# A change to a kernel

A Trainium2 kernel in Tile. Each change is traced through the code before it is run; then its result is given, and at the end why.

## The inputs

From the reference program:

~~~python
D_MODEL = 1024
BATCH = 1
SEQ = 256
DEPTH = 1
HEAD_DIM = 64
GRID_W = 64
NA_HEADS = 8
NA_KH_MAX = 8
NA_KW = 16
NA_QCB = NA_KW
NA_SPAN = 2 * NA_KW
SW_HEADS = 8
SW_KV_HEADS = 2
SW_WINDOW = 128
SW_BLOCK = 128
T5_BUCKETS = 32
T5_MAX_DIST = 128
FFN_HIDDEN = -(-8 * D_MODEL // (3 * 256)) * 256
A_W = NA_HEADS * HEAD_DIM
B_QW = SW_HEADS * HEAD_DIM
B_KVW = SW_KV_HEADS * HEAD_DIM
IN_WIDTHS = [A_W, A_W, A_W, B_QW, B_KVW, B_KVW, D_MODEL, D_MODEL]
IN_WIDTH = sum(IN_WIDTHS)
IN_SPLITS = list(np.cumsum(IN_WIDTHS)[:-1])
RMS_EPS = 1e-6
NEG_INF = -1e30
CHUNK = 64
MIX_WIDTH = D_MODEL
RET_WIDTH = MIX_WIDTH // 2
RWKV_WIDTH = MIX_WIDTH - RET_WIDTH
RET_HEADS = 4
RET_HEAD_DIM = RET_WIDTH // RET_HEADS
RWKV_HEAD_DIM = 64
RWKV_HEADS = RWKV_WIDTH // RWKV_HEAD_DIM
DECAY_LORA = 64
AAA_LORA = 64
GATE_LORA = 128
RWKV_COLS = 3 * RWKV_WIDTH + DECAY_LORA + AAA_LORA + GATE_LORA
IN_COLS = 4 * RET_WIDTH + RWKV_COLS
N_GROUPS = 4
EXPERTS_PER_GROUP = 8
TOP_K = 2
def setup_inputs(seed=0):
    out = dict(first_inputs(seed))
    for name, value in second_inputs(seed + 1).items():
        if name != "x":
            out[name + "_2"] = value
    return out
def setup_inputs(seed=0):
    import zlib
    import numpy as np
    out = dict(_drawn_inputs(seed))
    spreads = {}
    factors = {'q_norm_a': 3.502,
     'k_norm_a': 3.23,
     'q_norm_b': 4.144,
     'k_norm_b': 4.974,
     'sink_b': 6.514,
     't5_table': 3.097,
     'ret_gn_gain_2': 3.738,
     'rwkv_k_k_2': 3.939,
     'rwkv_gn_gain_2': 7.001,
     'norm2_gain_2': 2.877,
     'b_route_group_2': 8.0,
     'b_route_expert_2': 3.577,
     'final_norm_gain_2': 2.852}
    for name, (base, spread) in spreads.items():
        noise = np.random.default_rng([zlib.crc32(name.encode()), seed]).standard_normal(out[name].shape)
        drawn = base * np.exp(spread * noise) if base else spread * noise
        out[name] = __import__('jax').numpy.asarray(drawn.astype(out[name].dtype))
    for name, factor in factors.items():
        out[name] = (out[name] * factor).astype(out[name].dtype)
    return out
~~~

## The kernel

This version passes the check below. Parts that the changes do not touch are left out, as marked.

~~~python
import math
from contextlib import ExitStack
import numpy as np
import concourse.bass as bass
import concourse.tile as tile
from concourse import mybir
from concourse._compat import with_exitstack
from concourse.masks import make_identity
F32 = mybir.dt.float32
F32R = mybir.dt.float32r
I32 = mybir.dt.int32
AF = mybir.ActivationFunctionType
ALU = mybir.AluOpType
AX = mybir.AxisListType
PSUM = bass.MemoryType.PSUM
DRAM = bass.MemoryType.DRAM
D, T, TT, KC = 1024, 256, 2, 8
H = 8
FF = 2816
U1 = 1024
# ... lines 21 to 27 stand in the diff
def dense_plan():
    plan = []
    def tok(name, nk, c0, n, size):
        m = size // n
        plan.extend((name, k, min(m, nk - k), c0, n) for k in range(0, nk, m))
    def feat(name, nk, c0, n, size):
        w = size // nk
        plan.extend((name, 0, nk, c, w) for c in range(c0, c0 + n, w))
    for c0 in (0, 512, 1024, 1536):
# ... lines 37 to 39 left out
    for c0 in (0, 512):
        for b in "ab":
            feat("w_branch_" + b, 4, c0, 512, U1)
    for c0 in (0, 512):
        tok("w_out", 8, c0, 512, U1)
    for c0 in range(0, FF, 256):
        for w in ("w_gate", "w_up"):
            feat(w, 8, c0, 256, U1)
    for c0 in (0, 512):
        tok("w_down", 22, c0, 512, U1)
    for c0, n in ((3584, 256), (2560, 512), (3072, 512), (2048, 512)):
        feat("w_in_2", 8, c0, n, 1024)
    for c0 in range(0, 2048, 512):
        tok("w_in_2", 8, c0, 512, 1024)
    plan.extend(("w_out_2", k, 2, c0, 512) for k4 in (0, 4) for c0 in (0, 512) for k in (k4, k4 + 2))
    return plan
def constants():
# ... lines 57 to 67 left out
    half = np.arange(64, dtype=np.float32)
    inv = np.float32(10000.0) ** (-half / np.float32(64))
# ... lines 70 to 85 left out
    upto, before = same & (s <= t), same & (s < t)
# ... lines 87 to 90 left out
    for ch in range(4):
        cols.append(np.arange(H)[None, :] == 2 * ch + p[:, None] // 64)
# ... lines 93 to 107 left out
def model(ctx: ExitStack, tc: tile.TileContext, a: dict, out: bass.AP):
    nc = tc.nc
    V, S, G, PE, SP = nc.vector, nc.scalar, nc.gpsimd, nc.tensor, nc.sync
    def pool(name, bufs=1, st=ctx, **k):
        return st.enter_context(tc.tile_pool(name=name, bufs=bufs, reuse_waits="tile", **k))
# ... lines 113 to 115 left out
    dn = ExitStack()
    xt_p = pool("xt", 1, dn)
    xw = pool("xw", 2, dn)
    pst = ExitStack()
# ... lines 120 to 122 left out
    def acc():
        return ps.tile([128, 512], F32, name="acc", bufs=4)
# ... lines 125 to 131 left out
    G.memset(mhalf, -0.5)
    ones = cp.tile([128, 128], F32, name="ones")
    nc.gpsimd.memset(ones, 1.0)
    def row_bcast(ap, n, name, p=cp):
        t = p.tile([128, n], F32, name=name)
        SP.dma_start(t, bass.AP(tensor=ap.tensor, offset=ap.offset, ap=[[0, 128], [1, n]]))
        return t
    def rsqrt(ss, n, scale, eps, name, op=ALU.add):
        v = sm.tile([128, n], F32, name=name + "v", bufs=2)
        V.tensor_scalar(v, ss, scale, eps, op0=ALU.mult, op1=op)
        return newton(v, n, name)
    def newton(v, n, name):
        y = sm.tile([128, n], F32, name=name + "y", bufs=2)
        z = sm.tile([128, 16], F32, name="rsz", bufs=2)[:, :n]
        V.tensor_scalar(z.bitcast(I32), v.bitcast(I32), 1, None, op0=ALU.logical_shift_right)
        V.tensor_scalar(y.bitcast(I32), z.bitcast(I32), -1.0, float(0x5F3759DF), op0=ALU.mult, op1=ALU.add)
        for _ in range(3):
# ... lines 149 to 156 left out
    class Weights:
        def __init__(self, st, name, size, raw, parts):
            self.size, self.count, self.engines, self.between, self.loaded = size, 0, [(S, V)], [], {}
# ... lines 160 to 162 left out
        def load(self, *key):
            if key not in self.loaded:
                n = key[2] * key[4]
                r = self.loaded[key] = self.raw.tile([128, self.size], F32, name="raw")[:, :n]
                self.newest = SP.dma_start(r, bass.AP(tensor=a["dense"].tensor, offset=a["dense"].offset + where[key], ap=[[n, 128], [1, n]]))
            return self.loaded[key]
        def block(self, *key):
            _, _, nk, _, n = key
            r = self.load(*key)
# ... lines 172 to 174 left out
            self.last = split(r, h, l, *self.engines[self.count % len(self.engines)])
            if self.between:
                self.between.pop(0)()
            return h.rearrange("p (k c) -> p k c", k=nk), l.rearrange("p (k c) -> p k c", k=nk)
        def token_major(self, name, nk, c0, n, xh, xl):
            o = [acc(), acc()]
            step = self.size // n
            for k0 in range(0, nk, step):
                m = min(step, nk - k0)
                h, l = self.block(name, k0, m, c0, n)
                for t in range(TT):
                    ts = slice(t * 128, t * 128 + 128)
                    for k in range(m):
                        for i, (x_, w_) in enumerate(((xh, h), (xh, l), (xl, h))):
                            PE.matmul(o[t][:, :n], x_[:, k0 + k, ts], w_[:, k],
                                      start=(k0 + k == 0 and i == 0), stop=(k0 + k == nk - 1 and i == 2))
            return o
        def feature_major(self, name, nk, c0, n, xh, xl):
            step = self.size // nk
            for c in range(c0, c0 + n, step):
                h, l = self.block(name, 0, nk, c, step)
                for j in range(step // 128):
                    f = (c - c0) // 128 + j
                    if f % 2 == 0:
                        o = acc()
                    v = o[:, (f % 2) * T:(f % 2 + 1) * T]
                    js = slice(j * 128, j * 128 + 128)
                    for k in range(nk):
                        for i, (x_, w_) in enumerate(((xh, h), (xl, h), (xh, l))):
                            PE.matmul(v, w_[:, k, js], x_[:, k], start=(k == 0 and i == 0), stop=(k == nk - 1 and i == 2))
                    if f % 2:
                        yield f - 1, o.rearrange("p (j q) -> p j q", j=2)
    def split(src, hi, lo, first=S, second=V):
        if first is S:
            S.activation(hi, src, AF.Copy)
        else:
            first.tensor_copy(hi, src)
        return second.tensor_tensor(lo, src, hi.bitcast(F32), op=ALU.subtract)
    ce = cp.tile([128, 204], F32, name="moe_consts")
    desc4, desc32, slot = ce[:, 0:4], ce[:, 4:36], ce[:, 36:68]
    tri_e, own, neg4 = ce[:, 68:196], ce[:, 196:200], ce[:, 200:204]
    wr = xt_p.tile([128, KC, 36], F32, name="w_route")
    br = xt_p.tile([128, 36], F32, name="b_route")
# ... lines 218 to 221 left out
    class Normed:
        def __init__(self, i, whole=None, keep=None):
            self.gain = gains[:, i * KC:(i + 1) * KC]
            self.whole, self.keep = whole, keep
            if whole is None:
                self.xh = xt_p.tile([128, KC, T], F32R, name="xh")
                self.xl = xt_p.tile([128, KC, T], F32R, name="xl")
            self.ss = sm.tile([128, TT, 2], F32, name="ss", bufs=2)
        def part(self, t, g):
            ts, ks = slice(t * 128, t * 128 + 128), slice(4 * g, 4 * g + 4)
            p = tps()
            for k in range(4):
                PE.transpose(p[:, k * 128:k * 128 + 128], x[:, t, (4 * g + k) * 128:(4 * g + k + 1) * 128], ident)
            if self.keep is not None:
                z = self.keep[:, ks, ts]
            else:
# ... lines 238 to 244 stand in the diff
        def factors(self, rows=True):
            v = sm.tile([128, TT], F32, name="nrv", bufs=2)
            V.scalar_tensor_tensor(v, self.ss[:, :, 0], 1e-6, self.ss[:, :, 1], op0=ALU.add, op1=ALU.add)
            if not rows:
                self.rs = sm.tile([128, TT], F32, name="nry", bufs=2)
                G.tensor_tensor(self.rs, v, mhalf.to_broadcast([128, TT]), op=ALU.pow)
                return
            self.rs = newton(v, TT, "nr")
            self.rb = xw.tile([128, T], F32, name="rb", bufs=1)
# ... lines 254 to 258 left out
            S.activation(self.rb, p[:, :T], AF.Copy)
        def times_rows(self, z, o):
            V.tensor_tensor(z, o, self.rb[:, None, :].to_broadcast([128, 2, T]), op=ALU.mult)
    x = xp.tile([128, TT, D], F32, name="x")
    gains = cp.tile([128, 5 * KC + 4], F32, name="gains")
    wt = Weights(dn, "w", 1024, RAW, PARTS)
    for t in range(TT):
# ... lines 266 to 270 left out
        if t == 0:
            wt.load(*dense_plan()[0])
    hg = gains[:, 5 * KC:]
    b1 = ExitStack()
# ... lines 275 to 280 left out
    nm = Normed(0)
    for t in range(TT):
        for g in range(2):
            nm.part(t, g)
            if t + g == 0:
                made = nm.made
    xh, xl = nm.xh, nm.xl
    V.tensor_scalar(hg[:, 0:1], hg[:, 0:1], 0.125, None, op0=ALU.mult)
    V.tensor_scalar(hg[:, 2:3], hg[:, 2:3], 0.125, None, op0=ALU.mult)
    sink = row_bcast(a["sink_b"], H, "sink")
    mask = cp.tile([128, 64], F32, name="na_mask")
    SP.dma_start(mask, a["na_mask"])
    def head_norm_rows(o, nh, name, swap=False):
        ss = sm.tile([128, TT, nh], F32, name="hss", bufs=2)
        qs = []
        for t in range(TT):
            sq = w2k([128, nh, 64], "sq", 0)
            q = aw.tile([128, nh, 64], F32, name="qn", tag="qn" if nh == H else "qn2", bufs=2)
            o3 = o[t][:, :nh * 64].rearrange("p (h d) -> p h d", d=64)
            f = nm.rs[:, t:t + 1]
# ... lines 301 to 309 left out
        for t in range(TT):
            V.tensor_tensor(qs[t], qs[t], rs[:, t * nh:(t + 1) * nh, None].to_broadcast([128, nh, 64]), op=ALU.mult)
        return qs
    qTa = q8([128, H, T], F32, "qTa")
    qTb = q8([128, H, T], F32, "qTb")
# ... lines 315 to 318 left out
    for s in range(2):
        z = slice((1 - s) * 64, (1 - s) * 64 + 64)
        G.memset(qTa[z, s::2, :], 0.0)
        G.memset(qTb[z, s * 4:s * 4 + 4, :], 0.0)
    def q_rows(c0, pairs):
        return head_norm_rows(wt.token_major("w_in", KC, c0, 512, xh, xl), H, "q", pairs)
    def q_side(qs, qT, gcol, pairs):
        for t, q in enumerate(qs):
# ... lines 327 to 334 left out
    bias_a = at.tile([128, TT, H, T], F32, name="bias_a")
    bias_b = at.tile([128, H, 384], F32, name="bias_b")
# ... lines 337 to 340 left out
    hot, tmask, trow = (aw.tile([128, 512], F32, name="t5", tag="sc", bufs=4) for _ in range(3))
    tab = at.tile([128, H], F32, name="t5_tab")
# ... lines 343 to 346 left out
    def t5_operands():
        G.memset(tab, 0.0)
        SP.dma_start(tab[:32], a["t5_table"])
        SP.dma_start(hot, a["t5_hot"])
        SP.dma_start(tmask[:H], bass.AP(tensor=a["t5_mask"].tensor, offset=a["t5_mask"].offset, ap=[[0, 8], [1, 512]]))
    def read_bias_a(t):
# ... lines 353 to 356 left out
        for r in range(0, 32, 8):
            G.tensor_tensor(rows[:, r:r + 8], bass.AP(tensor=st.tensor, offset=st.offset + 31 * r, ap=[st.ap[0], [31, 8], [1, 64]]),
                            mask[:, None, :].to_broadcast([128, 8, 64]), op=ALU.add)
    def write_row_b():
        p = sps()
        PE.matmul(p[:H], tab, hot, start=True, stop=True)
        V.tensor_tensor(trow[:H], p[:H], tmask[:H], op=ALU.add)
        SP.dma_start(row_b, trow[:H])
# ... lines 365 to 368 left out
    def k_rows():
        return head_norm_rows(wt.token_major("w_in", KC, 512, 512, xh, xl), H, "k")
    def k_side(qs):
        for t, q in enumerate(qs):
# ... lines 373 to 376 left out
    def project_va():
        o = wt.token_major("w_in", KC, 1024, 512, xh, xl)
        for t in range(TT):
            S.activation(va[:, t], o[t], AF.Copy, scale=nm.rs[:, t:t + 1])
    def kv_rows():
        o = wt.token_major("w_in", KC, 2048, 256, xh, xl)
        for t in range(TT):
            S.activation(vb[:, t], o[t][:, 128:256], AF.Copy, scale=nm.rs[:, t:t + 1])
        return head_norm_rows(o, 2, "kb")
    def kb_side(qs):
        for t, q in enumerate(qs):
# ... lines 388 to 429 left out
    def gather_values(b, j):
        po = acc()
        for i, sc in enumerate(pend.pop((b, j))):
            values(b, 2 * j + i, sc, po)
        split(po[:, :T], oT[b][0][:, j, :], oT[b][1][:, j, :])
    sg = {}
    def gate(b, c0, e):
        if b not in sg:
            sg[b] = at.tile([128, KC, T], F32, name=f"sg_{b}")
        for f, o in wt.feature_major("w_in", KC, c0 + e * 128, 256, xh, xl):
            nm.times_rows(sg[b][:, e:e + 2, :], o)
            S.activation(sg[b][:, e:e + 2, :], sg[b][:, e:e + 2, :], AF.Sigmoid)
    nothing = lambda: None
    wt.between = [nothing, nm.factors, t5_operands, nothing, nothing, write_rows_a, nothing, write_row_b, nothing,
                  lambda: read_bias_a(0), nothing, lambda: read_bias_a(1), nothing, write_rows_b, nothing, read_bias_b,
                  router_operands]
    with tc.issue_after(made.ins):
        o = wt.token_major("w_in", KC, 0, 512, xh, xl)
    qs = head_norm_rows(o, H, "q")
# ... lines 449 to 457 left out
    wt.engines = [(S, V), (V, G)]
    fill = [lambda b=b, c0=c0, e=e: gate(b, c0, e) for b, c0 in (("a", 2304), ("b", 3328)) for e in range(0, KC, 2)]
    pairs = [(b, j) for b in "ab" for j in range(4)]
    for i, f in enumerate(fill):
# ... lines 462 to 469 left out
    wt.engines = [(S, V), (S, G)]
    yh = q8([128, KC, T], F32R, "yh")
    yl = q8([128, KC, T], F32R, "yl")
    for g in range(2):
        for (f, oa), (_, ob) in zip(*(wt.feature_major("w_branch_" + b, 4, g * 512, 512, *oT[b]) for b in "ab")):
# ... lines 475 to 478 left out
            G.tensor_tensor(ya, ya, yb, op=ALU.add)
            split(ya, yh[:, e:e + 2, :], yl[:, e:e + 2, :])
    def add_rows(w, nk, xh, xl, then):
        for g in range(2):
            o = wt.token_major(w, nk, g * 512, 512, xh, xl)
# ... lines 484 to 487 left out
    nm = Normed(1)
    wt.engines = [(S, V)]
    add_rows("w_out", KC, yh, yl, nm.part)
    wt.engines = [(S, V), (S, G)]
    b1.close()
# ... lines 493 to 495 left out
        return rings[turn % RING].tile([128, 4096], F32, name="mw")
# ... lines 497 to 502 left out
    loads = [(w, q, j) for q in range(8) for w in (w_g, w_u, w_d) for j in range(4) if q < 7 or w is not w_d]
# ... lines 504 to 506 left out
    def more_rings(n, st=ctx):
        for _ in range(n):
            rings.append(pool(f"ring{len(rings)}", 1, st, side="right"))
        prefetch()
    fs = ExitStack()
    fp = pool("ffn", 1, fs)
    fw = pool("ffw", 2, fs)
    nm.factors()
# ... lines 515 to 517 left out
    def first_gate_up():
        o = acc(), acc()
        for j in range(2):
            blocks = [wt.block(w, 0, KC, j * 128, 128) for w in ("w_gate", "w_up")]
            for k0 in (0, 4):
                for z, (h, l) in zip(o, blocks):
                    for k in range(k0, k0 + 4):
                        for i, (x_, w_) in enumerate(((nm.xh, h), (nm.xl, h), (nm.xh, l))):
                            PE.matmul(z[:, j * T:(j + 1) * T], w_[:, k], x_[:, k], start=(k == 0 and i == 0), stop=(k == KC - 1 and i == 2))
        return [z.rearrange("p (j q) -> p j q", j=2) for z in o]
    for f in range(0, NF, 2):
        if f:
            (_, og), = wt.feature_major("w_gate", KC, f * 128, 256, nm.xh, nm.xl)
            (_, ou), = wt.feature_major("w_up", KC, f * 128, 256, nm.xh, nm.xl)
        else:
            og, ou = first_gate_up()
            more_rings(RINGS[0])
        sl = fw.tile([128, 2, T], F32, name="sl")
        up = fw.tile([128, 2, T], F32, name="up")
        nm.times_rows(sl, og)
        S.activation(sl, sl, AF.Silu)
        nm.times_rows(up, ou)
        G.tensor_tensor(sl, up, sl, op=ALU.mult)
        split(sl, uh[:, f:f + 2, :], ul[:, f:f + 2, :])
    wt.engines = [(S, V), (S, G)]
    xs = ExitStack()
    x32 = pool("x32", 1, xs, side="right").tile([128, KC, T], F32, name="x32")
    nm = Normed(2, keep=x32)
# ... lines 546 to 554 stand in the diff
    mw = pool("mixw", 2, m1)
    RW = 2048
    def r4(shape, name):
        p = later if name in ("ag", "pin", "pex", "kf", "az1", "uv1", "rr", "sc1", "bkt1", "yi") else \
            sooner if name in ("dec", "pinv", "u", "sq", "az0", "uv0", "sc0", "bkt0") else mr
        return p.tile(shape, F32, name=name, tag="r4", bufs=4 if p is mr else None)
    def w2(shape, name):
        return mp.tile(shape, F32, name=name, tag="w2", bufs=4)
# ... lines 563 to 565 left out
    emask = cm[:, 384:448]
    sel = cm[:, 448:480].rearrange("p (c h) -> p c h", c=4)
    selT = cm[:, 480:992].rearrange("p (c f) -> p c f", c=4)
    bmask, eye = cm[:, 992:996], cm[:, 996:1252]
    vrow = ma.tile([30, 128], F32, name="vrow")
    SP.dma_start(vrow, a["vecs"])
    p = tps()
    PE.transpose(p[:, :30], vrow, ident[:30, :30])
# ... lines 574 to 579 stand in the diff
    G.memset(ups[0:64, 1], 0.0)
    SP.dma_start(ups[0:64, 0], a["rwkv_w_up_2"][0])
    SP.dma_start(ups[64:128, 1], a["rwkv_a_up_2"][0])
    SP.dma_start(gup, a["rwkv_g_up_2"][0])
    w0 = w2([128, 512], "w0")
    SP.dma_start(w0, bass.AP(tensor=a["rwkv_w0_2"].tensor, offset=a["rwkv_w0_2"].offset, ap=[[0, 128], [1, 512]]))
# ... lines 586 to 602 stand in the diff
    lora, vf = r4([128, 2, T], "lora"), r4([128, 4, T], "vf")
    ka1 = ma.tile([128, 4], F32, name="ka1")
    omu = ma.tile([128, 14], F32, name="omu")
    V.tensor_scalar(omu, mu, -1.0, 1.0, op0=ALU.mult, op1=ALU.add)
    em = ma.tile([128, 4, 4, 64], F32, name="em")
    V.tensor_scalar(ka1, ka_g, -1.0, 1.0, op0=ALU.mult, op1=ALU.add)
    shifted(lora, RW + 1536, 2, 12)
    S.activation(lora[0:64, 0], lora[0:64, 0], AF.Tanh)
# ... lines 611 to 621 left out
    gg = mp.tile([128, TT, 512], F32, name="gg")
    for t in range(TT):
        o = sps()
        PE.matmul(o, lora[:, 1, t * 128:(t + 1) * 128], gup, start=True, stop=True)
        S.activation(gg[:, t], o, AF.Copy)
# ... lines 627 to 638 left out
    pend = mp.tile([128, 4, 4], F32, name="pend")
    V.tensor_copy(pend, pin[:, :, 63::64])
    o = sps()
    for t in range(TT):
        for c in range(4):
            PE.matmul(o[:, t * H:(t + 1) * H], sq[:, c, t * 128:(t + 1) * 128], sel[:, c], start=(c == 0), stop=(c == 3))
    kd = rsqrt(o[:, :TT * H], TT * H, 1.0, 1e-24, "kn", ALU.max)
    az = {t: r4([128, 4, 2, 128], f"az{t}") for t in (1, 0)}
    bk = ma.tile([128, 4, 4, 128], F32, name="bk")
    ch = lambda z, s: z.rearrange("p c (j q) -> p c j q", q=64)[:, :, s::2]
    half = lambda s: slice(s * 64, s * 64 + 64)
# ... lines 650 to 659 stand in the diff
        PE.transpose(p[:H, t * 128:(t + 1) * 128], kd[:, t * H:(t + 1) * H], ident)
    S.activation(kn, p[:H, :T], AF.Copy)
    for c2 in range(2):
        o = sps()
        for j in range(2):
            PE.matmul(o[:, j * T:(j + 1) * T], selT[:H, 2 * c2 + j], kn, start=True, stop=True)
        V.tensor_tensor(u[:, 2 * c2:2 * c2 + 2], u[:, 2 * c2:2 * c2 + 2], o.rearrange("p (j q) -> p j q", j=2), op=ALU.mult)
    for t in range(TT):
        ts = slice(t * 128, t * 128 + 128)
        V.scalar_tensor_tensor(az[t][:, :, 0], u[:, :, ts], -1.0, pex[:, :, ts], op0=ALU.mult, op1=ALU.mult)
    V.tensor_tensor(u, u, ag, op=ALU.mult)
    for s in range(2):
        V.tensor_tensor(bk[:, :, s::2, half(s)], ch(kf, s), ch(pinv, s), op=ALU.mult)
    for s in range(2):
        V.tensor_tensor(bk[:, :, s::2, half(1 - s)], ch(u, s), ch(pinv, s), op=ALU.mult)
    rf = r4([128, 4, T], "rf")
    shifted(rf, RW, 4, 0)
    uv = {}
    for t in range(TT):
        uv[t] = r4([128, 2, 512], f"uv{t}")
        G.memset(uv[t], 0.0)
# ... lines 681 to 683 left out
        for s in range(2):
            S.activation(uv[t][half(s), s], p[half(s)], AF.Copy)
# ... lines 686 to 692 left out
    ret_g = row_bcast(a["ret_gn_gain_2"], 512, "ret_g", mr)
    rw = mr.tile([128, 4, 384], F32, name="ret_w")
    SP.dma_start(rw, a["ret_w"])
    def rotate(c0):
        o = wt.token_major("w_in_2", KC, c0, 512, xh, xl)
        ys = []
        for t in range(TT):
            cs, sn = rope[:, t, 0], rope[:, t, 1]
            z = w2([128, 4, 128], "rz")
            y = w2([128, 4, 128], "ry")
            o3, f = o[t].rearrange("p (h d) -> p h d", h=4), nm.rs[:, t:t + 1]
            for i in range(2):
                V.scalar_tensor_tensor(z[:, :, i * 64:(i + 1) * 64], o3[:, :, (1 - i) * 64:(2 - i) * 64], f,
                                       sn[:, None, i * 64:(i + 1) * 64].to_broadcast([128, 4, 64]), op0=ALU.mult, op1=ALU.mult)
            V.scalar_tensor_tensor(y, o3, f, cs[:, None, :].to_broadcast([128, 4, 128]), op0=ALU.mult, op1=ALU.mult)
# ... lines 708 to 716 left out
    def project_values():
        o = wt.token_major("w_in_2", KC, 1024, 512, xh, xl)
        for t in range(TT):
            S.activation(rv[:, t], o[t], AF.Copy, scale=nm.rs[:, t:t + 1])
    def project_gate():
        o = wt.token_major("w_in_2", KC, 1536, 512, xh, xl)
        for t in range(TT):
            S.activation(rg[:, t], o[t], AF.Silu, scale=nm.rs[:, t:t + 1])
            G.tensor_tensor(rg[:, t], rg[:, t], ret_g, op=ALU.mult)
    rq_rows = rotate(0)
    bonus = mp.tile([128, TT, H], F32, name="bonus")
    for t in range(TT):
        o = sps()
        for c in range(4):
            PE.matmul(o[:, :H], rf[:, c, t * 128:(t + 1) * 128], sel[:, c], start=(c == 0), stop=(c == 3))
        V.tensor_copy(bonus[:, t], o[:, :H])
# ... lines 733 to 735 left out
    for t in range(TT):
        sc[t] = r4([128, 2, H, 64], f"sc{t}")
    for t in range(TT):
        am = {}
        for s in range(2):
            b, o = half(1 - s), (acc(), acc())
            for j in range(4):
                for g in range(2):
                    PE.matmul(o[g][:, j * 128:(j + 1) * 128].rearrange("p (k q) -> p k q", k=2), bk[half(g), j, 2 * t + s],
                              az[t][half(g), j, :, half(s)], start=True, stop=True)
            for g in range(2):
                o3 = o[g].rearrange("p (j q) -> p j q", j=4)
                am[s, g] = mw.tile([128, 4, 64], F32, name="am", bufs=4)
                V.tensor_tensor(am[s, g], o3[:, :, 0:64], smask[:, None, 0:64].to_broadcast([128, 4, 64]), op=ALU.mult)
                V.tensor_tensor(sc[t][:, s, g::2], o3[:, :, 64:128], smask[:, None, 64:128].to_broadcast([128, 4, 64]), op=ALU.mult)
                SP.dma_start(lt_d[2 * t + g, :, 1 - s, :4096].rearrange("j (p q) -> p j q", q=64), am[s, g][b])
                G.tensor_tensor(em[b, 2 * t + g], am[s, g][b], emask[b, None, :].to_broadcast([64, 4, 64]), op=ALU.mult)
# ... lines 753 to 758 left out
        for g in range(2):
            om = sps()
            for s in range(2):
                for j in range(4):
                    h = 2 * j + g
                    PE.matmul(om[half(1 - s), j * 64:(j + 1) * 64], am[s, g][:, j], uv[t][:, s, h * 64:(h + 1) * 64], start=True, stop=True)
# ... lines 765 to 768 left out
    xb = mw.tile([128, 2, 16, 16], F32, name="xb", bufs=1)
    tb = mw.tile([128, 256], F32, name="tb", bufs=1)
    x_d = dram.tile([2, 128, 256], F32, name="x_d")
    SP.dma_start(lb, bass.AP(tensor=lt_d.tensor, offset=lt_d.offset, ap=[[1040, 128], [64, 16], [1, 16]]))
    x0 = xb[:, 0]
    V.tensor_copy(x0, eye.rearrange("p (i j) -> p i j", i=16))
    for s in range(15):
        n, m = 15 - s, s + 1
# ... lines 777 to 783 stand in the diff
        for k in range(2):
            SP.dma_start(xc[:, k], bass.AP(tensor=x_d.tensor, offset=x_d.offset + k * 32768, ap=[[16, 128], [2048, 16], [1, 16]]))
    rk_rows = rotate(512)
    rk = r4([128, 4, T], "rk")
    rv, rg = r4([128, TT, 512], "rv"), r4([128, TT, 512], "rg")
    def after_load(f):
        def later_on():
# ... lines 791 to 799 stand in the diff
        p = tps()
        for k in range(4):
            PE.transpose(p[:, k * 128:(k + 1) * 128], y[:, k * 128:(k + 1) * 128], ident)
        ts = slice(t * 128, t * 128 + 128)
        split(p.rearrange("p (k q) -> p k q", k=4), mixh[:, k0:k0 + 4, ts], mixl[:, k0:k0 + 4, ts])
    ro, rs_ = [], {}
    def ret_scores(h):
        o = sps()
        PE.matmul(o[:, :T], rk[:, h, :128], rq[:, h, :], start=True, stop=True)
        PE.matmul(o[:, T:T + 128], rk[:, h, 128:], rq[:, h, 128:], start=True, stop=True)
        z = rs_[h] = w2([128, 512], "rs")
        V.tensor_tensor(z[:, :T], o[:, :T], rw[:, h, :T], op=ALU.mult)
        V.tensor_tensor(z[:, T:T + 128], o[:, T:T + 128], rw[:, h, T:], op=ALU.mult)
    def ret_values(h):
        z, hs = rs_[h], slice(h * 128, h * 128 + 128)
        if not ro:
            ro.extend((acc(), acc()))
        PE.matmul(ro[0][:, hs], z[:, 0:128], rv[:, 0, hs], start=True, stop=True)
        PE.matmul(ro[1][:, hs], z[:, 128:256], rv[:, 0, hs], start=True, stop=False)
        PE.matmul(ro[1][:, hs], z[:, 256:384], rv[:, 1, hs], start=False, stop=True)
    def in_turn(*fs):
# ... lines 821 to 827 stand in the diff
        o3 = ro[t].rearrange("p (h d) -> p h d", h=4)
        m, q = (sm.tile([128, 4], F32, name="rn" + n, bufs=2) for n in "mq")
        y = w2([128, 4, 128], "rety")
        j = xw.tile([128, 512], F32, name="xq")
        V.tensor_reduce(m, o3, axis=AX.X, op=ALU.add)
        V.tensor_scalar(m, m, -1.0 / 128, None, op0=ALU.mult)
        for h in range(4):
            S.activation(y[:, h], o3[:, h], AF.Identity, bias=m[:, h:h + 1])
# ... lines 836 to 838 left out
        G.tensor_tensor(m, q, mhalf.to_broadcast([128, 4]), op=ALU.pow)
        for h in range(4):
            V.scalar_tensor_tensor(y[:, h], y[:, h], m[:, h:h + 1], rg[:, t, h * 128:(h + 1) * 128], op0=ALU.mult, op1=ALU.mult)
        ry.append(y.rearrange("p h d -> p (h d)"))
    yi = r4([128, TT, 2, 4, 64], "yi")
    xis = []
    for t in range(TT):
        xi = mw.tile([128, 2, 4, 64], F32, name="xi", bufs=2)
        V.tensor_tensor(xi.rearrange("p g j (b q) -> p (g j) b q", q=16), xc[:, 0, 8 * t:8 * t + 8, None, :].to_broadcast([128, 8, 4, 16]),
                        bmask[:, None, :, None].to_broadcast([128, 8, 4, 16]), op=ALU.mult)
# ... lines 849 to 852 left out
    def four(o, lhs, rhs):
        for j in range(4):
            for b in (half(0), half(1)):
# ... lines 856 to 866 left out
        y = yi[:, t, g]
        oa, ob = four(tps(), pt[t, g], pp[t, g]), four(sps(), pp[t, g], y)
        S.activation(xis[t][:, g], oa, AF.Copy)
        V.tensor_tensor(y, y, ob, op=ALU.add)
    def third_step(t):
        for g in range(2):
            y = yi[:, t, g]
            V.tensor_tensor(y, y, four(sps() if g else tps(), xis[t][:, g], y), op=ALU.add)
# ... lines 875 to 885 stand in the diff
    mret.close()
    xs.close()
    pst.close()
# ... lines 889 to 896 stand in the diff
            if fill:
                with tc.issue_after(step.ins):
                    fill.pop(0)()
        yo = ps.tile([128, 512], F32, name="yo", bufs=1)
        for s in range(2):
            j = 2 * t + s
            b = half(1 - s)
            if j:
                before, o = state[j], (sps(), sps())
                for i in range(4):
                    for g in range(2):
                        step = PE.matmul(o[g][b, i * 64:(i + 1) * 64], az[t][half(g), i, 0, half(s)], before[half(g), i],
# ... lines 909 to 912 left out
            for g in range(2):
# ... lines 914 to 916 left out
                z = uv[t][b, s].rearrange("p (i d) -> p i d", d=64)[:, g::2]
# ... lines 918 to 922 left out
            if j < 3:
                new = mp.tile([128, 4, 64], F32, name="state", bufs=2)
# ... lines 925 to 927 left out
                for h in range(H):
                    hs = slice(h * 64, h * 64 + 64)
                    step = PE.matmul(o[half(h % 2), half(h // 2)], bkt[t][:, s, hs], uv[t][:, s, hs], start=not j, stop=not j or h >= H - 2)
                V.tensor_tensor(new, o[:, :T].rearrange("p (c v) -> p c v", c=4), pend[:, :, j:j + 1].to_broadcast([128, 4, 64]), op=ALU.mult)
                state[j + 1] = new
                if len(diagonal) < 2:
                    diagonal.append(w2([128, 4, 128], "bd"))
                    G.memset(diagonal[j], 0.0)
                for r in (half(0), half(1)):
                    G.tensor_copy(diagonal[j % 2][r, :, r], new[r])
            for c in range(4):
                if j:
                    PE.matmul(yo[half(s), c * 128:(c + 1) * 128], az[t][:, c, 1, half(s)], diagonal[(j - 1) % 2][:, c], start=True, stop=False)
                for h in (2 * c, 2 * c + 1):
# ... lines 942 to 956 stand in the diff
        V.tensor_reduce(m, by_head(o), axis=AX.X, op=ALU.add)
        V.tensor_scalar(m, m, -1.0 / 64, None, op0=ALU.mult)
        V.tensor_tensor(by_head(y), by_head(o), wide_m, op=ALU.add)
        S.activation(j, y, AF.Square)
        V.tensor_reduce(v, by_head(j), axis=AX.X, op=ALU.add)
        V.tensor_scalar(v, v, 1.0 / 64, 64e-5, op0=ALU.mult, op1=ALU.add)
        G.tensor_tensor(m, v, mhalf.to_broadcast([128, H]), op=ALU.pow)
# ... lines 964 to 970 stand in the diff
        if (g, t) not in po:
            po[g, t] = acc()
        if (k0, g) not in parts:
            parts[k0, g] = wt.block("w_out_2", k0, 2, g * 512, 512)
        h, l = parts[k0, g]
        ts = slice(t * 128, t * 128 + 128)
        for k in range(2):
            for i, (x_, w_) in enumerate(((mixh, h), (mixh, l), (mixl, h))):
# ... lines 979 to 995 stand in the diff
    pl = [sps(), sps()]
    def routed(t, g):
        nm.part(t, g)
# ... lines 999 to 1005 stand in the diff
                s = slice(g * 512, g * 512 + 512)
                V.tensor_tensor(x[:, t, s], po[g, t], x[:, t, s], op=ALU.add)
                last = routed(t, g)
    nm.factors(False)
    with tc.issue_after(last.ins):
        idle = ps.tile([128, 512], F32, name="yo", bufs=1)
        for _ in range(IDLE):
            PE.matmul(idle[:, :128], ones, ident, start=True, stop=True)
    lg = mo.tile([128, TT, 36], F32, name="lg")
    for t in range(TT):
# ... lines 1016 to 1022 stand in the diff
    def wide(name, n=NE):
        return mo.tile([128, TT, n], F32, name=name)
    gm, gi, gw, pen, elm = v2("gm"), v2("gi"), wide("gw", 4), wide("pen", 4), wide("elm")
    V.tensor_reduce(gm, gl, axis=AX.X, op=ALU.max)
    for t in range(TT):
        V.scalar_tensor_tensor(gw[:, t], gl[:, t], gm[:, t:t + 1], desc4, op0=ALU.is_equal, op1=ALU.mult)
    V.tensor_reduce(gi, gw, axis=AX.X, op=ALU.max)
    for t in range(TT):
        V.scalar_tensor_tensor(pen[:, t], gw[:, t], gi[:, t:t + 1], neg4, op0=ALU.not_equal, op1=ALU.mult)
    V.tensor_tensor(elm.rearrange("p t (g e) -> p t g e", e=8), el.rearrange("p t (g e) -> p t g e", e=8),
                    pen[:, :, :, None].to_broadcast([128, TT, 4, 8]), op=ALU.add)
# ... lines 1034 to 1042 left out
    V.tensor_scalar(tied, tied, 64.0, None, op0=ALU.mult)
# ... lines 1044 to 1054 left out
    def places(q, pos):
        oh = mo.tile([128, TT, 4, CAP], F32, name="oh")
        for t in range(TT):
            last = V.tensor_tensor(oh[:, t], pos[:, t, 4 * q:4 * q + 4, None].to_broadcast([128, 4, CAP]),
                                   slot[:, None, :].to_broadcast([128, 4, CAP]), op=ALU.is_equal)
# ... lines 1060 to 1062 left out
    with tc.issue_after(first.ins):
# ... lines 1064 to 1066 left out
        V.tensor_tensor(ge, gl, gm[:, :, None].to_broadcast([128, TT, 4]), op=ALU.subtract)
        S.activation(ge, ge, AF.Exp)
        gp = v2("gp")
        V.tensor_reduce(gp, ge, axis=AX.X, op=ALU.add)
# ... lines 1071 to 1086 left out
    pst.close()
# ... lines 1088 to 1090 left out
    def gather(cols, xg, k0, nk):
        n = xg.shape[2]
        p = ps_g.tile([128, 512], F32, name="gu")[:, :nk * n]
        for i in range(nk):
            for t in range(TT):
                PE.matmul(p[:, i * n:(i + 1) * n], x[:, t, (k0 + i) * 128:(k0 + i + 1) * 128], cols(t), start=(t == 0), stop=(t == 1))
        V.tensor_tensor(xg[:, k0:k0 + nk], p.rearrange("p (i s) -> p i s", i=nk),
                        gains[:, 3 * KC + k0:3 * KC + k0 + nk, None].to_broadcast([128, nk, n]), op=ALU.mult)
    def hidden(gate, up, f, pw):
        sl = pw.tile([128, 512], F32, name="sl")
        S.activation(sl, gate, AF.Silu, scale=f)
# ... lines 1102 to 1110 left out
    def slot_side(cols, wcols, mask, pw):
# ... lines 1112 to 1115 left out
        for i, c in enumerate((wcols, lambda t: nm.rs[:, t:t + 1])):
# ... lines 1117 to 1121 left out
        if mask is None:
# ... lines 1123 to 1132 left out
        S.activation(yh_, y, AF.Copy, scale=sw[:, 0:1])
# ... lines 1134 to 1136 left out
    for q in range(NE // 4):
# ... lines 1138 to 1141 left out
        for k0, nk in ((0, 2), (2, 2)) if q == 0 else ((0, 4), (4, 4)):
            gather(cols, xg, k0, nk)
        for n, w in (("g", w_g), ("u", w_u)):
            pg[n] = ps_g.tile([128, 512], F32, name="gu")
            for j in range(4):
                ws = quarter(w, q, j)
                for k, e in ((k, e) for k in range(2) for e in range(4)):
                    PE.matmul(pg[n][32 * e:32 * e + 32], xg[:, 2 * j + k, 32 * e:32 * e + 32], ws[:, e, k * 512:(k + 1) * 512],
# ... lines 1150 to 1154 left out
        if not last:
            oh, _ = places(q + 1, pos)
# ... lines 1157 to 1167 left out
        py = [ps_g.tile([128, 512], F32, name="gu") for _ in range(2)]
        for k in range(4):
            ws = quarter(w_d, q, k)
            for i in range(2):
                for e in range(4):
                    PE.matmul(py[i][32 * e:32 * e + 32], hT[:, k, 32 * e:32 * e + 32],
                              ws[:, e, i * 512:(i + 1) * 512], start=(k == 0), stop=(k == 3), tile_position=(0, 32 * e))
        for i in range(2):
            yh_, yl_ = weighted(py[i], sw, ew)
            for t in range(TT):
                for n, z in enumerate((yh_, yl_)):
                    PE.matmul(yacc[t][i], oT_[:, t * 128:(t + 1) * 128], z, start=(q == 0 and n == 0), stop=(q == NE // 4 - 2 and n == 1))
    wl, at_ = {}, 0
    for n_slot, blocks in enumerate(LAST):
        r, used = slot_of(len(loads) + n_slot), 0
        for i, k0, nk in blocks:
# ... lines 1184 to 1187 left out
            for k in range(nk):
                wl[i, k0 + k] = z[:, k]
# ... lines 1190 to 1198 left out
    def squares(i, quick):
        c0, n = PIECES[i]
# ... lines 1201 to 1212 left out
        if i < end:
            (G if quick else V).tensor_tensor(fing[:, :, c0:c0 + n], fin[:, :, c0:c0 + n],
                                              g_fin[:, None, c0:c0 + n].to_broadcast([128, TT, n]), op=ALU.mult)
    for i, (c0, n) in enumerate(PIECES):
        py = ps_g.tile([128, 512], F32, name="gu")[:, :n]
# ... lines 1218 to 1227 left out
        for t in range(TT):
            for z in ys:
                o_ = oT_[:, t * 128:(t + 1) * 128]
                PE.matmul(yacc[t][i % 2][:, :n], o_.bitcast(F32) if short else o_, z, start=z is ys[0], stop=z is ys[-1])
# ... lines 1232 to 1234 left out
    with tc.If(many > CAP):
# ... lines 1236 to 1239 left out
        of = spare[:, 512:1024].rearrange("p (t s) -> p t s", t=2)
        slots = spare[:, 1024:1024 + T]
# ... lines 1242 to 1248 left out
        def rows(w, e, i):
            r = slot_of(len(loads) + len(LAST) + 3 + i)
            SP.dma_start(r.rearrange("p (j f) -> p j f", j=4), w[:, :, bass.ds(e, 1)].rearrange("j p o f -> p j (o f)"))
            return r.rearrange("p (k f) -> p k f", f=1024 if w is w_d else 512)
        with tc.For_i(0, NE, 1) as e:
            wg, wu, wd = (rows(w, e, i) for i, w in enumerate((w_g, w_u, w_d)))
            for t in range(TT):
                V.tensor_scalar(of[:, t], slots, left[:, t, 0:1], None, op0=ALU.is_equal)
            for k0 in range(0, KC, 2):
                gather(lambda t: of[:, t], xg, k0, 2)
            for m in range(2):
                ms = slice(m * 128, m * 128 + 128)
                oT_, sw = slot_side(lambda t: of[:, t, ms], lambda t: wleft[:, t, 0:1], None, ew)
                for w in (wg, wu):
# ... lines 1263 to 1265 left out
                    if w is wg:
                        V.tensor_copy(gate, p)
                hT = hidden(gate, p, sw[:, 1:2], ew)
                for i in range(2):
# ... lines 1270 to 1273 left out
                    for t in range(TT):
                        p = ps_t.tile([128, 512], F32, name="pt")
                        for n, z in enumerate((yh_, yl_)):
# ... lines 1277 to 1282 left out
        V.tensor_tensor(fin, fin, extra, op=ALU.add)
# ... lines 1284 to 1286 left out
    G.tensor_tensor(rs, v, mhalf.to_broadcast([128, TT]), op=ALU.pow)
    c0 = PIECES[end][0]
# ... lines 1289 to 1294 left out
    me.close()
def layouts(ins):
    ins = dict(ins)
    row = lambda n: ins[n].reshape(-1, 128)
    ins["vecs"] = np.concatenate([row(n + "_2") for n in ("rwkv_mu", "rwkv_a0", "rwkv_k_k", "rwkv_k_a", "rwkv_r_k")])
    ins["gains"] = np.concatenate([ins.pop(n)[0].reshape(KC, 128).T for n in ("norm_mix", "norm_ffn", "norm1_gain_2")]
                                  + [ins.pop("norm2_gain_2")[0].reshape(KC, 128).T,
                                     ins.pop("final_norm_gain_2").reshape(KC, 128).T]
                                  + [np.tile(ins.pop(n)[0], 2)[:, None] for n in ("q_norm_a", "k_norm_a", "q_norm_b", "k_norm_b")], 1)
    rpb = np.transpose(ins.pop("rpb_a")[0], (2, 0, 1))
    pad = np.zeros(48, rpb.dtype)
    ins["rpb_t"] = np.concatenate([pad] + [rpb[:, 7 - r:11 - r].reshape(-1) for r in range(4)] + [pad])
    blocks = []
    for name, k0, nk, c0, n in dense_plan():
        w = ins[name][0][k0 * 128:(k0 + nk) * 128, c0:c0 + n]
        blocks.append(w.reshape(nk, 128, n).transpose(1, 0, 2).reshape(-1))
    ins["dense"] = np.concatenate(blocks)
    for name in {b[0] for b in dense_plan()}:
        del ins[name]
    for name, k in ("w_gate_2", 2), ("w_up_2", 2), ("w_down_2", 1):
        w = ins[name][0]
        ins[name] = w.reshape(32, 4, k, 128, -1).transpose(1, 3, 0, 2, 4).reshape(4, 128, 32, 1024)
    last = ins["w_down_2"][:, :, 28:].transpose(1, 0, 2, 3)
    ins["w_last"] = np.concatenate([last[:, k0:k0 + nk, :, PIECES[i][0]:sum(PIECES[i])].reshape(-1)
                                    for blocks in LAST for i, k0, nk in blocks])
    ins["w_route"] = np.concatenate([ins.pop("w_route_group_2")[0], ins.pop("w_route_expert_2")[0]], 1)
    ins["b_route"] = np.concatenate([ins.pop("b_route_group_2")[0], ins.pop("b_route_expert_2")[0]])
    return ins
# ... lines 1323 to 1333 left out
~~~

## The check

Each version is built for the chip and then run in the instruction-level simulator with its race detector on. The run must end, and the outputs must be finite and agree with the reference within bounds. A version can fail by a data race, a semaphore race, a deadlock, NaN or inf, wrong values, a read of memory that it has not written, or a refusal by the build. The simulator fills memory that was never written with NaN and refuses most reads of bytes that still belong to an earlier tile. Tile gives a tile its slot at its first write; tiles of one tag take their slots in the order in which the code first writes them, while other ready work may be reordered; a deadlock over slots is found when the kernel is built.

## Change 1, to the kernel above

~~~diff
--- before.py
+++ after.py
@@ -21,7 +21,7 @@
 NEG = -1e30
 RAW, PARTS = 3, 3
 IDLE = 15
-RINGS = 1, 4, 1, 3, 3
+RINGS = 1, 4, 1, 2, 1, 3
 RING = sum(RINGS)
 PIECES = (0, 512), (512, 256), (768, 128), (896, 128)
 LAST = ((0, 0, 2),), ((0, 2, 2),), ((1, 0, 4),), ((2, 0, 4), (3, 0, 4))
@@ -238,7 +238,7 @@
                 z = self.whole[g][:, :, ts] if self.whole is not None else aw.tile([128, 4, 128], F32, name="xs")
             V.tensor_tensor(z, p.rearrange("p (k q) -> p k q", k=4), self.gain[:, ks, None].to_broadcast([128, 4, 128]),
                             op=ALU.mult)
-            if self.whole is None and self.keep is None:
+            if self.whole is None:
                 self.made = split(z, self.xh[:, ks, ts], self.xl[:, ks, ts])
             j = xw.tile([128, 512], F32, name="xq")
             S.activation(j, x[:, t, g * 512:(g + 1) * 512], AF.Square, scale=D ** -0.5, accum_out=self.ss[:, t, g:g + 1])
@@ -546,9 +546,9 @@
     add_rows("w_down", NF, uh, ul, nm.part)
     nm.factors()
     fs.close()
-    m2, mt, mret, m1 = (ExitStack() for _ in range(4))
+    m2, ml, mt, mret, m1 = (ExitStack() for _ in range(5))
     mp = pool("mix", 1, m2)
-    later = pool("mix_later", 6, m2)
+    later = pool("mix_later", 6, ml)
     sooner = pool("mix_sooner", 4, mt)
     mr = pool("ret", 1, mret)
     ma = pool("mixa", 1, m1)
@@ -574,6 +574,8 @@
     vec = ma.tile([128, 30], F32, name="vec")
     V.tensor_copy(vec, p[:, :30])
     mu, a0, kk_g, ka_g, rk_g = vec[:, :14], vec[:, 14:18], vec[:, 18:22], vec[:, 22:26], vec[:, 26:30]
+    xh, xl = nm.xh, nm.xl
+    wt.engines = [(S, V)]
     ups = r4([128, 2, 512], "ups")
     gup = r4([128, 512], "gup")
     G.memset(ups[64:128, 0], 0.0)
@@ -586,17 +588,18 @@
     def shifted(f, c0, nch, m0):
         fs = mw.tile([128, 4, T + 1], F32, name="fs", bufs=1)
         G.memset(fs[:, :nch, 0:1], 0.0)
-        for j in range(0, nch, 2):
-            ws = [wt.load("w_in_2", 0, KC, c0 + i * 128, 128).rearrange("p (k c) -> p k c", k=KC) for i in (j, j + 1)]
-            o = acc(), acc()
-            for k0 in (0, 4):
-                for w_, z in zip(ws, o):
-                    for k in range(k0, k0 + 4):
-                        PE.matmul(z[:, :T], w_[:, k], x32[:, k], start=(k == 0), stop=(k == KC - 1))
-            for i, z in zip((j, j + 1), o):
-                V.tensor_tensor(fs[:, i, 1:], z[:, :T], nm.rb, op=ALU.mult)
+        for j, o in whole_weights(c0) if nch == 2 else wt.feature_major("w_in_2", KC, c0, 512, xh, xl):
+            nm.times_rows(fs[:, j:j + 2, 1:], o)
+            for i in (j, j + 1):
                 S.activation(f[:, i], fs[:, i, 1:], AF.Copy, scale=omu[:, m0 + i:m0 + i + 1])
                 V.scalar_tensor_tensor(f[:, i], fs[:, i, :T], mu[:, m0 + i:m0 + i + 1], f[:, i], op0=ALU.mult, op1=ALU.add)
+    def whole_weights(c0):
+        ws = [wt.load("w_in_2", 0, KC, c0 + i * 128, 128).rearrange("p (k c) -> p k c", k=KC) for i in range(2)]
+        o = acc()
+        for i, w_ in enumerate(ws):
+            for k in range(KC):
+                PE.matmul(o[:, i * T:(i + 1) * T], w_[:, k], x32[:, k], start=(k == 0), stop=(k == KC - 1))
+        yield 0, o.rearrange("p (j q) -> p j q", j=2)
     ag, pin, pex, kf = (r4([128, 4, T], n) for n in ("ag", "pin", "pex", "kf"))
     kn = ma.tile([H, T], F32, name="kn")
     dec, pinv, u, sq = r4([128, TT, 512], "dec"), *(r4([128, 4, T], n) for n in ("pinv", "u", "sq"))
@@ -650,10 +653,6 @@
     for c in range(4):
         S.activation(sq[:, c], ag[:, c], AF.Identity, bias=ka1[:, c:c + 1], scale=ka_g[:, c:c + 1])
     V.tensor_tensor(kf, kf, sq, op=ALU.mult)
-    xh, xl = (xt_p.tile([128, KC, T], F32R, name=n) for n in ("xh", "xl"))
-    for g in range(2):
-        split(x32[:, 4 * g:4 * g + 4], xh[:, 4 * g:4 * g + 4], xl[:, 4 * g:4 * g + 4])
-    wt.engines = [(S, V)]
     shifted(vf, RW + 1024, 4, 8)
     p = tps()
     for t in range(TT):
@@ -777,7 +776,7 @@
         z = tb[:, :n * m].rearrange("p (i j) -> p i j", i=n)
         G.tensor_tensor(z, lb[:, s, m:, None].to_broadcast([128, n, m]), x0[:, s:m, :m].to_broadcast([128, n, m]), op=ALU.mult)
         G.tensor_tensor(x0[:, m:, :m], x0[:, m:, :m], z, op=ALU.add)
-    G.tensor_copy(xb[:, 1], x0.rearrange("p i j -> p j i"))
+    spread = G.tensor_copy(xb[:, 1], x0.rearrange("p i j -> p j i"))
     xc = mw.tile([128, 2, 16, 16], F32, name="xc", bufs=1)
     def spread_blocks():
         SP.dma_start(x_d.rearrange("k p q -> p k q"), xb.rearrange("p k i j -> p k (i j)"))
@@ -791,9 +790,17 @@
             with tc.issue_after(wt.newest.ins):
                 f()
         return later_on
-    wt.between = [nothing, nothing, after_load(spread_blocks)]
     project_values()
     rotated(rk_rows, rk, 128 ** -0.5)
+    gn = row_bcast(a["rwkv_gn_gain_2"], 512, "gn", mp)
+    bv = [mp.tile([128, 512], F32, name="bv", bufs=2) for _ in range(TT)]
+    with tc.issue_after(spread.ins):
+        for t in range(TT):
+            for s in range(2):
+                G.tensor_tensor(bv[t][half(s)].rearrange("p (h d) -> p h d", h=H), uv[t][half(s), s].rearrange("p (h d) -> p h d", h=H),
+                                bonus[half(s), t, :, None].to_broadcast([64, H, 64]), op=ALU.mult)
+            G.tensor_tensor(bv[t], bv[t], gg[:, t], op=ALU.mult)
+            G.tensor_tensor(gg[:, t], gg[:, t], gn, op=ALU.mult)
     mixh = xt_p.tile([128, KC, T], F32R, name="mixh", tag="xh")
     mixl = xt_p.tile([128, KC, T], F32R, name="mixl", tag="xl")
     def to_mixed(y, t, k0):
@@ -821,7 +828,7 @@
         return lambda: [f(i) for f, i in fs]
     wt.between = [in_turn((ret_scores, 0), (ret_scores, 1)),
                   in_turn((ret_values, 0), (ret_values, 1), (ret_scores, 2), (ret_scores, 3)),
-                  in_turn((ret_values, 2), (ret_values, 3))]
+                  in_turn((ret_values, 2), (ret_values, 3)), after_load(spread_blocks)]
     project_gate()
     ry = []
     for t in range(TT):
@@ -875,11 +882,12 @@
     for t in range(TT):
         for g in range(2):
             first_step(t, g)
-        to_mixed(ry[t], t, 0)
+        if t:
+            to_mixed(ry[0], 0, 0)
         for g in range(2):
             second_step(t, g)
-    for t in range(TT):
         third_step(t)
+    to_mixed(ry[1], 1, 0)
     for k0, g in ((0, 0), (2, 0), (0, 1)):
         wt.load("w_out_2", k0, 2, g * 512, 512)
     m1.close()
@@ -889,8 +897,7 @@
     ps = pool("ps2", 2, pst, space=PSUM)
     tp_bufs = 1
     more_rings(RINGS[1])
-    gn = row_bcast(a["rwkv_gn_gain_2"], 512, "gn", mp)
-    state, diagonal, yr, bv = {}, [], {}, {}
+    state, diagonal, yr = {}, [], {}
     def recur(t, fill=()):
         fill = list(fill)
         def behind(step):
@@ -942,15 +949,9 @@
                     hs = slice(h * 64, h * 64 + 64)
                     step = PE.matmul(yo[half(s), hs], sc[t][:, s, h], uv[t][:, s, hs], start=not j, stop=not j or h % 2 == 1)
             behind(step)
-        yr[t] = mp.tile([128, 512], F32, name="wy", bufs=2), yo
-        bv[t] = uv[t][:, 0]
-        for s in range(2):
-            G.tensor_tensor(bv[t][half(s)].rearrange("p (h d) -> p h d", h=H), uv[t][half(s), s].rearrange("p (h d) -> p h d", h=H),
-                            bonus[half(s), t, :, None].to_broadcast([64, H, 64]), op=ALU.mult)
-        G.tensor_tensor(bv[t], bv[t], gg[:, t], op=ALU.mult)
-        G.tensor_tensor(gg[:, t], gg[:, t], gn, op=ALU.mult)
+        yr[t] = yo
     def finish_rows(t):
-        y, o = yr[t]
+        y, o = w2([128, 512], "wy"), yr[t]
         by_head = lambda z: z.rearrange("p (h d) -> p h d", h=H)
         m, v = (sm.tile([128, H], F32, name="wn" + n, bufs=2) for n in "mv")
         j, wide_m = xw.tile([128, 512], F32, name="xq"), m[:, :, None].to_broadcast([128, H, 64])
@@ -964,7 +965,7 @@
         V.tensor_tensor(by_head(y), by_head(y), wide_m, op=ALU.mult)
         V.tensor_tensor(y, y, gg[:, t], op=ALU.mult)
         V.tensor_tensor(y, y, bv[t], op=ALU.add)
-        to_mixed(y, t, 4)
+        return y
     po = {}
     parts = {}
     def mix_out(k0, g, t):
@@ -979,17 +980,22 @@
                 PE.matmul(po[g, t], x_[:, k0 + k, ts], w_[:, k], start=(k0 + k == 0 and i == 0), stop=(k0 + k == KC - 1 and i == 2))
     halves = [lambda g=g, k0=k0, t=t: mix_out(k0, g, t) for g in range(2) for k0 in (0, 2) for t in range(TT)]
     recur(0, halves[:4])
-    finish_rows(0)
-    mt.close()
-    more_rings(RINGS[2])
-    recur(1, halves[4:])
-    for k0, g in ((4, 0), (6, 0), (4, 1), (6, 1)):
+    late = [(4, 0), (6, 0), (4, 1), (6, 1)]
+    for k0, g in late[:3]:
         wt.load("w_out_2", k0, 2, g * 512, 512)
-    finish_rows(1)
+    with tc.issue_after(wt.newest.ins):
+        mt.close()
+        more_rings(RINGS[2])
+    y = finish_rows(0)
+    recur(1, halves[4:] + [lambda: to_mixed(y, 0, 4), lambda: mix_out(4, 0, 0)])
+    ml.close()
+    more_rings(RINGS[3])
+    wt.load("w_out_2", 6, 2, 512, 512)
+    to_mixed(finish_rows(1), 1, 4)
     m2.close()
     NE, CAP = 32, 32
     me = ExitStack()
-    more_rings(RINGS[3], me)
+    more_rings(RINGS[4], me)
     mo = pool("moe", 1, me, side="right")
     xT = [wt.raw.tile([128, 1024], F32, name="raw").rearrange("p (k t) -> p k t", k=4) for _ in range(2)]
     nm = Normed(3, xT)
@@ -999,7 +1005,7 @@
         for k in range(4 * g, 4 * g + 4):
             last = PE.matmul(pl[t][:, :36], xT[g][:, k - 4 * g, t * 128:(t + 1) * 128], wr[:, k], start=(k == 0), stop=(k == KC - 1))
         return last
-    for t, blocks in ((0, ((4, 0), (6, 0), (4, 1))), (1, ((4, 0), (6, 0), (4, 1))), (0, ((6, 1),)), (1, ((6, 1),))):
+    for t, blocks in ((0, ((6, 0), (4, 1))), (1, ((4, 0), (6, 0), (4, 1))), (0, ((6, 1),)), (1, ((6, 1),))):
         for k0, g in blocks:
             mix_out(k0, g, t)
             if k0 == 6:
@@ -1016,7 +1022,7 @@
         V.scalar_tensor_tensor(lg[:, t], pl[t][:, :36], nm.rs[:, t:t + 1], br, op0=ALU.mult, op1=ALU.add)
     dn.close()
     ew = pool("moew", 1, me)
-    more_rings(RINGS[4], me)
+    more_rings(RINGS[5], me)
     gl, el = lg[:, :, 0:4], lg[:, :, 4:36]
     def v2(name):
         return sm.tile([128, TT], F32, name=name, bufs=1)
~~~

### Trace

1. The hunks in order.
   - `RINGS` becomes 1, 4, 1, 2, 1, 3. The sum is 12 before and after.
   - `Normed.part` also splits into `xh`, `xl` when `keep` is set.
   - `later` moves from `m2` to a new stack `ml`.
   - `xh, xl = nm.xh, nm.xl` and `wt.engines` are set earlier.
   - `shifted` uses `feature_major` for four chunks and `whole_weights` for two. It touches acc banks, `raw` and the parts tiles.
   - The late split of `x32` goes.
   - `spread` names a G copy. `spread_blocks` moves to the fourth `between` entry of `project_gate`.
   - `gn`, `bv` and the scaling of `gg` move ahead of `recur`, with `bv` in its own `mp` tiles.
   - `to_mixed(ry[...])` and `third_step` are reordered.
   - `wy` moves to tag `w2`, and `finish_rows` returns `y`.
   - Three late `w_out_2` loads move between `recur(0)` and `recur(1)`. `to_mixed` and `mix_out(4, 0, 0)` become fill of `recur(1)`. Ring growth is redistributed.

2. `Normed(2, keep=x32)`: are `xh` and `xl` written under those names before `shifted` reads them? `whole is None`, so `__init__` makes both. Each `part(t, g)` writes `z = self.keep[:, ks, ts]` and then splits that slice. t = 0, 1 and g = 0, 1 cover 8 chunks by 256 tokens. The old FFN `xh` leaves its single slot after its gate and up matmuls, which precede `w_down`. This closes.

3. `shifted`, four chunks: `step` = 1024 // 8 = 128. For f = 0 an acc is made and columns 0:256 written; for f = 1, columns 256:512, then `yield 0`. f = 2 makes a fresh acc, and f = 3 yields 2. So `fs[:, 0:2, 1:]` and `fs[:, 2:4, 1:]` are written, each [128, 2, 256], the shape `times_rows` takes. The second half's `start=True` clears the bank's written bits, as the Trainium skill's PSUM page states, but the first half has already finished accumulating, so its data stay. `whole_weights` has the same form. V reads PSUM once per instruction, with `rb` in SBUF. This closes.

4. `between`: `project_gate` runs blocks for k0 = 0, 2, 4, 6, so four entries pop and `spread_blocks` is the last. `xc` is first read by the `xi` products, later in the code. This closes.

5. Does the early `bv` read values that `recur` later changes? `bv` reads `uv[t][half(s), s]`. `recur` works on `uv[t][b, s]` with `b = half(1 - s)`, the other half. The source is written by `S.activation(uv[t][half(s), s], ...)` beforehand, and `bonus` and `gg` are also filled beforehand. `gg` is read by `bv` before the `gn` multiply in code order. G touches only SBUF here. This closes.

6. `w2` has 4 slots. The late order is `rety` twice, `bd` twice, `wy` twice. `wy` of t = 0 needs a `rety` slot, whose reader `to_mixed(ry[0], 0, 0)` is earlier. The two `bd` tiles stay held through `recur(1)` and two slots remain for `wy`. This closes.

7. Pool order: left stacks open as m2, ml, mt, mret, m1 and close in reverse. `mp` trades 4 KiB of `wy` for 4 KiB of `bv`. Closing `ml` frees 6 × 4 KiB = 24 KiB, and two rings want 32 KiB; the 8 KiB of slack cannot be formed because many pools stand in omitted lines. This stays open as a lesser doubt.

8. The raw weight tiles: `RAW, PARTS = 3, 3`, and `load` makes `self.raw.tile(..., name="raw")` and writes it by DMA at once if the key is new. Write (k0, g) for a `w_out_2` block. Before `recur`, the code loads (0,0), (2,0), (0,1) into slots A, B, C. `recur(0, halves[:4])` runs `mix_out` for (0,0) and (2,0), t = 0, 1. Their splits free A and B. (0,1) is still unsplit.

9. Next, `for k0, g in late[:3]: wt.load(...)` makes (4,0), (6,0), (4,1). (4,0) takes A and (6,0) takes B. (4,1) needs C, which the split of (0,1) frees. Is that already a cycle? That split is the first fill of `recur(1)`. It needs only raw (0,1) and the third parts slot, so it can run and C passes to (4,1). No cycle here.

10. `halves[4:]` is (0,1) t0, (0,1) t1, (2,1) t0, (2,1) t1; then come `to_mixed` and `mix_out(4, 0, 0)`. Was (2,1) loaded before? The early list holds (0,0), (2,0), (0,1), and `late[:3]` holds (4,0), (6,0), (4,1). Neither has (2,1). So `mix_out(2, 1, 0)` calls `wt.block`, and its `self.load` creates the seventh raw tile, after (4,1) in code order.

11. Which slot can (2,1) get? A, B and C hold (4,0), (6,0), (4,1). Each is freed only when its `split` has read it. (4,0)'s split is in `mix_out(4, 0, 0)`, after (2,1) in the fill; the (6,0) and (4,1) splits come after `recur(1)`.

12. Could the scheduler run the (4,0) split early? It first writes a parts tile of the tag shared by all blocks. Tiles of one tag are first written in code order, so (2,1)'s parts tile comes first. That write reads raw (2,1), which waits for a raw slot. Hence load (2,1) → release of raw (4,0) → split of (4,0) → first write of (2,1)'s parts → load (2,1). More parts slots becoming free does not break this, nor can (2,1) overtake (4,1) for C, since raw order is fixed too. Omitted lines 172-174 stand in `block` after its `load`; the printed uses of `h` and `l` as tiles leave no sign of an earlier load of (2,1).

13. In the old code the late loads stood after `recur(1)`, so (2,1) came fourth and took A. The new position puts three unsplit blocks ahead of it in a three-slot ring.

14. Ranking: the slot cycle of steps 10 to 12 holds on every schedule and is found when the kernel is built. The ring space in step 7 is only a possibility. The forecast is a deadlock over the `raw` slots.

Verdict before the run: it deadlocks (chance of passing: 5 in 100).

### Result

The version deadlocked.

~~~text
DeadlockException: Deadlock detected!
Tile mw_6386 (needed by I-6387, InstDMACopy from kernel.py::501) is waiting for a slot of tag 'mw' (without tag= or offset=, a tile's tag is its name) of pool 'ring0' (bufs=1); all of that tag's slots are held by mw_2297.
Tile raw_5845 (needed by I-5846, InstDMACopy from kernel.py::167) is waiting for a slot of tag 'raw' (without tag= or offset=, a tile's tag is its name) of pool 'w_raw' (bufs=3); all of that tag's slots are held by raw_5750, raw_5752, raw_5754.
Tile mw_6396 (needed by I-6397, InstDMACopy from kernel.py::501) is waiting for a slot of tag 'mw' (without tag= or offset=, a tile's tag is its name) of pool 'ring1' (bufs=1); all of that tag's slots are held by mw_5620.
Tile mw_6406 (needed by I-6407, InstDMACopy from kernel.py::501) is waiting for a slot of tag 'mw' (without tag= or offset=, a tile's tag is its name) of pool 'ring2' (bufs=1); all of that tag's slots are held by mw_5622.
Tile mw_6416 (needed by I-6417, InstDMACopy from kernel.py::501) is waiting for a slot of tag 'mw' (without tag= or offset=, a tile's tag is its name) of pool 'ring3' (bufs=1); all of that tag's slots are held by mw_5624.
Tile mw_6427 (needed by I-6428, InstDMACopy from kernel.py::501) is waiting for a slot of tag 'mw' (without tag= or offset=, a tile's tag is its name) of pool 'ring4' (bufs=1); all of that tag's slots are held by mw_5626.
Tile mw_6437 (needed by I-6438, InstDMACopy from kernel.py::501) is waiting for a slot of tag 'mw' (without tag= or offset=, a tile's tag is its name) of pool 'ring5' (bufs=1); all of that tag's slots are held by mw_5760.
Tile mw_6447 (needed by I-6448, InstDMACopy from kernel.py::501) is waiting for a slot of tag 'mw' (without tag= or offset=, a tile's tag is its name) of pool 'ring6' (bufs=1); all of that tag's slots are held by mw_5923.
[cut]
~~~

## Trying a fix

Steps 10 to 12 found it: raw_5845 is (2,1), and raw_5750, raw_5752, raw_5754 are (4,0), (6,0), (4,1). The mw waits printed before the cut likely follow from it. A repair must load (2,1) before them and postpone (4,1), as three slots allow.

~~~diff
--- before.py
+++ after.py
@@ -981,5 +981,5 @@
     halves = [lambda g=g, k0=k0, t=t: mix_out(k0, g, t) for g in range(2) for k0 in (0, 2) for t in range(TT)]
     recur(0, halves[:4])
-    late = [(4, 0), (6, 0), (4, 1), (6, 1)]
+    late = [(2, 1), (4, 0), (6, 0), (4, 1), (6, 1)]
     for k0, g in late[:3]:
         wt.load("w_out_2", k0, 2, g * 512, 512)
@@ -991,5 +991,6 @@
     ml.close()
     more_rings(RINGS[3])
-    wt.load("w_out_2", 6, 2, 512, 512)
+    for k0, g in late[3:]:
+        wt.load("w_out_2", k0, 2, g * 512, 512)
     to_mixed(finish_rows(1), 1, 4)
     m2.close()
~~~

Loads now follow the order of splits: (2,1), (4,0), (6,0) take the slots of (0,0), (2,0), (0,1), then (4,1) and (6,1) those of (2,1) and (4,0). The xT tiles follow on the slots of (6,0) and (4,1), split before their first writes. Doubts are the 24 KiB freed for two rings and whether recur(1) reaches all six fill entries, since some behind calls may stand in left-out lines. Passing is likely. Chance of passing: 82 in 100.

The patched version passed the check.

The pass confirms the load order, the ring space after `ml.close()` and that `recur(1)` reaches all six fills, which the forecast doubted because of left-out lines. The patch cures the fault, though it was not run on a chip. It gives up loading (4,1) ahead of `recur(1)`. The "must" written before the patch is too strict: by the slot rule (2,1) needs only to come before the last of the three, and with (2,1) first, (4,1) could stand fourth, after `more_rings(RINGS[2])`. No run tested the change's other hunks alone.

## Why change 1 failed

The rule is the build's slot rule: tiles of one tag are first written in code order, and a slot comes free only after the last use of its tile. A tile made on demand must therefore not stand behind a full ring of tiles whose releases all wait for it. Later code order of their uses is not enough, since ready work may be reordered; here the order of the parts tiles holds the splits of the three behind that of (2,1). Before the change the late loads stood after `recur(1)`, by which time `halves[4:]` had already made and split (2,1).

On a chip. The build stops while the instructions are being ordered, so no program exists and nothing reaches a chip.

The trace in hindsight. Steps 10 to 12 decided the case, and they hold: (2,1) was in neither load list, and the three tiles ahead of it were split only after it. Step 12 relied on left-out lines 172-174 holding no earlier load; the run bears that out. It also relied on them for the parts tag that all blocks share; the deadlock agrees with this, but the printed messages do not show it. Step 7's doubt about space is settled: the patched version closes the same `ml`, opens the same two rings and passes.

To carry over. When loads of a prefetched ring are moved ahead of other consumers, list the tiles in the code order of their first writes against the slot count, and check that each tile created on demand can get a slot whose release does not depend on that tile.
